# A change to a kernel

A Trainium2 kernel in raw Bass. Each change is traced through the code before it is run; then its result is given, and at the end why.

## The inputs

From the reference program:

~~~python
D_MODEL = 1024
BATCH = 1
SEQ = 256
DEPTH = 1
GRID_W = 64
NA_HEADS = 8
NA_HEAD_DIM = 64
NA_WIN_ROWS_MAX = 8
NA_WIN_COLS = 16
NA_WIDTH = NA_HEADS * NA_HEAD_DIM
MLA_HEADS = 8
MLA_Q_RANK = 256
MLA_KV_RANK = 128
MLA_NOPE_DIM = 64
MLA_ROPE_DIM = 32
MLA_V_DIM = 64
MLA_QK_DIM = MLA_NOPE_DIM + MLA_ROPE_DIM
MLA_WIDTH = MLA_HEADS * MLA_V_DIM
ROPE_THETA = 10000.0
ATTN_BLOCK = 128
IN_SPLITS = (NA_WIDTH, NA_WIDTH, NA_WIDTH, MLA_Q_RANK, MLA_KV_RANK, MLA_ROPE_DIM, D_MODEL, D_MODEL)
IN_COLS = 3 * NA_WIDTH + MLA_Q_RANK + MLA_KV_RANK + MLA_ROPE_DIM + 2 * D_MODEL
N_EXPERTS = 64
TOP_K = 8
N_GROUPS = 8
TOPK_GROUPS = 4
EXPERT_FF = 256
SHARED_FF = 256
ROUTED_SCALE = 2.5
MOE_CHUNK = 128
EPS = 1e-6
NEG_BIG = -1e30
DEPTH_2 = 2
CTX_LEN = 256
CHUNK = 128
A_HEADS = 4
A_HEAD_DIM = 128
A_W = A_HEADS * A_HEAD_DIM
B_GROUPS = 4
B_GROUP_DIM = 128
B_W = B_GROUPS * B_GROUP_DIM
AB_IN = 3 * A_W + 2 * B_W
AB_OUT = A_W + B_W
C_HEADS = 16
C_KV_HEADS = 4
C_HEAD_DIM = 64
def setup_inputs(seed=0):
    out = dict(first_inputs(seed))
    for name, value in second_inputs(seed + 1).items():
        if name != "x":
            out[name + "_2"] = value
    return out
def setup_inputs(seed=0):
    import zlib
    import numpy as np
    out = dict(_drawn_inputs(seed))
    spreads = {}
    factors = {'g_norm1': 8.0,
     'g_na_q': 8.0,
     'g_na_k': 8.0,
     'na_rpb': 8.0,
     'g_q_lat': 8.0,
     'w_uq': 3.748,
     'g_kv_lat': 8.0,
     'g_mla_q': 8.0,
     'g_mla_k': 8.0,
     'ctx_2': 4.189,
     'norm_g_2': 7.477,
     'ada_b_2': 3.0,
     'v_norm_g_2': 8.0,
     'spatial_b_2': 8.0,
     'sink_logit_2': 8.0,
     'final_g_2': 2.884}
    for name, (base, spread) in spreads.items():
        noise = np.random.default_rng([zlib.crc32(name.encode()), seed]).standard_normal(out[name].shape)
        drawn = base * np.exp(spread * noise) if base else spread * noise
        out[name] = __import__('jax').numpy.asarray(drawn.astype(out[name].dtype))
    for name, factor in factors.items():
        out[name] = (out[name] * factor).astype(out[name].dtype)
    return out
~~~

## The kernel

This version passes the check below. Parts that the changes do not touch are left out, as marked.

~~~python
from contextlib import ExitStack
import numpy as np
import concourse.bass as bass
from concourse import mybir
ALU = mybir.AluOpType
ACT = mybir.ActivationFunctionType
F32 = mybir.dt.float32
BF16 = mybir.dt.bfloat16
I32 = mybir.dt.int32
U32 = mybir.dt.uint32
AXX = mybir.AxisListType.X
P = 128
D = 1024
KT = D // P
T = 256
TT = T // P
E = 64
# ... lines 18 to 21 left out
SLOTS = 64
# ... lines 23 to 30 left out
EPS = 1e-6
# ... lines 32 to 38 stand in the diff
                b2=48, vg=4, fg=8, ebias=64, sink=16, sb=512)
def offsets(widths):
    at, out = 0, {}
# ... lines 42 to 44 left out
    return out, at
# ... lines 46 to 52 stand in the diff
        sems = {}
        def S(name):
            if name not in sems:
# ... lines 56 to 68 stand in the diff
        ones = sb("ones", [P, P])
        rstd = sb("rstd", [P, 512])
# ... lines 71 to 79 left out
        def cc(name, a=0, b=None):
            src, at = (cs, C_AT) if name in C_AT else (cs2, C2_AT)
            lo, hi = at[name]
            return src[:, lo + a:(hi if b is None else lo + b)]
        def vv(name, a=0, b=None):
            lo, hi = V_AT[name]
            return ve[:, lo + a:(hi if b is None else lo + b)]
# ... lines 87 to 97 left out
        braw = ar(14336, 8 * RUN, 8, RUN)
# ... lines 99 to 104 left out
        small = pT[:, :, :].rearrange("p a b -> p (a b)")
        hbf = arena[:, 0:3072].bitcast(BF16).rearrange("p (q t d) -> p q t d", q=3, t=2)
        htok = ar(3072, 1024, 2, 512)
# ... lines 108 to 116 left out
        shg = ar(12352, 512, 2, 256)
        shu = ar(12864, 512, 2, 256)
        small2 = pr[:, :, :].rearrange("p a b -> p (a b)")
# ... lines 120 to 131 left out
        lg = small[:, 0:128].rearrange("p (a b) -> p a b", a=2)
# ... lines 133 to 142 left out
        pos1 = small[:, 1224:1352].rearrange("p (a b) -> p a b", a=2)
# ... lines 144 to 149 stand in the diff
        smt = ar(11264, 1024, 2, 512)
# ... lines 151 to 160 left out
        outT = ar(0, 2048, 8, 256)
# ... lines 162 to 166 left out
        def full(eng, name):
            b, n = place[name]
            eng.wait_ge(psum_full[b], n + 1)
        def done(eng, name):
            b, n = place[name]
            eng.wait_ge(psum_done[b], n + 1)
        def bk(name):
            return bank[place[name][0]]
        def emptied(ins, name):
            ins.then_inc(psum_done[place[name][0]], 1)
        slab_in = [S(f"slab_in{k}") for k in range(RING)]
        slabs = []
        slab_end = []
# ... lines 180 to 191 left out
        def probs(kind, h):
            if kind == "c":
# ... lines 194 to 199 stand in the diff
        PAIR_USE = ("gu_half", "gu_full", "d_full")
# ... lines 201 to 203 left out
        def _(pe):
            mmul = nc.tensor.matmul
            def open_group(name, b):
                if uses[b]:
                    pe.wait_ge(psum_done[b], uses[b])
                place[name] = (b, uses[b])
                uses[b] += 1
                return bank[b]
            def close_group(ins, name):
                ins.then_inc(psum_full[place[name][0]], 1)
# ... lines 214 to 219 left out
                return ring[:, n % RING, :], n
# ... lines 221 to 246 stand in the diff
                    if squared:
                        pe.wait_ge(S(squared), k + 1)
                    mm = mmul(o[:, 0:n_tok], ones[:], hT[:, k, 0:n_tok] if src is None else src(k),
                              start=(k == 0), stop=(k == tiles - 1))
                close_group(mm, name)
            def h_tile(name, k):
                pe.wait_ge(S(name), (2 if name in ("h3", "h4") else 1) * (k + 1))
            def t_tiles(tag, src, n_tiles, b, n_tok, ready=None):
                w, n = take_slab(src)
                w = w.rearrange("p (k c) -> p k c", k=8)
                for t in range(n_tiles):
                    name = (tag, t)
                    o = open_group(name, b[t % len(b)])
                    for k in range(KT):
                        if ready and t == 0:
                            h_tile(ready, k)
                        mm = mmul(o[:, 0:n_tok], w[:, k, t * P:(t + 1) * P], hT[:, k, 0:n_tok],
                                  start=(k == 0), stop=(k == KT - 1))
                    close_group(mm, name)
                slab_end[n] = name
# ... lines 267 to 279 left out
            def attention(kind):
# ... lines 281 to 323 left out
# ... lines 324 to 329 stand in the diff
                    turn(2 * i + 1)
                    values(i)
# ... lines 332 to 343 stand in the diff
# ... lines 344 to 365 left out
            def gate_tiles(s):
                t_tiles(f"gt{s}", ("in", 8 + s), 2, [1, 2], 256)
# ... lines 368 to 374 stand in the diff
# ... lines 375 to 390 left out
            for t in range(2):
# ... lines 392 to 398 stand in the diff
                close_group(mmul(o[0:96, :], cs[0:96, C_AT["perm96"][0]:C_AT["perm96"][1]],
# ... lines 400 to 402 left out
# ... lines 403 to 421 stand in the diff
                wa, na = take_slab(("pna", half))
                wb, nb = take_slab(("pmla", half))
                for t in range(4):
                    d = 4 * half + t
                    for tag, w, y0, b in (("pn", wa, 0, 0), ("pm", wb, 4, 1)):
# ... lines 427 to 430 left out
# ... lines 431 to 461 stand in the diff
            mmul(o[:, 64:128], ones[:], mask[:, 0, :], start=True, stop=False)
# ... lines 463 to 510 left out
                    mm = nc.tensor.transpose(bank[B_D][:, P * f:P * f + P], hid[:, P * f:P * f + P], cc("ident"))
                for t in range(TT):
                    mm = nc.tensor.transpose(bank[B_D][:, 2 * P + P * t:3 * P + P * t], selg[:, t, :], cc("ident"))
# ... lines 514 to 551 left out
                    mm = nc.tensor.transpose(o[:, P * k:P * k + P], acc[:, g // 2, at:at + P], cc("ident"))
# ... lines 553 to 624 left out
        def _(sp):
            def load(n):
                slot = n % RING
                src = slabs[n]
# ... lines 629 to 635 stand in the diff
                load(n)
            def pair_slabs(m, experts):
                for j in range(PER_E):
# ... lines 639 to 641 left out
                    else:
                        sp.wait_ge(S(PAIR_USE[j]), m)
                    for u in range(UN):
                        sp.dma_start(ring[:, (exp0 + UN * j + u) % RING, :], exp_d[experts[u], j]).then_inc(S(f"item_in{u}{j}"), 16)
# ... lines 646 to 658 left out
            for n in range(exp0 + RING, len(slabs)):
                if n < after + RING:
                    sp.wait_ge(S(PAIR_USE[(n - exp0 - RING) // UN]), more + PAIRS)
# ... lines 662 to 665 left out
        def _(pool):
            g = nc.gpsimd
            g.memset(silc[:], 0.0).then_inc(S("silc_zero"), 1)
# ... lines 669 to 675 stand in the diff
                    pool.wait_ge(S("rope_tab"), 1)
                    for gg in range(4):
                        full(pool, ("qsw", gg))
                        for hh in range(2):
# ... lines 680 to 687 stand in the diff
                    r = braw[:, h, :]
# ... lines 689 to 691 left out
                    g.tensor_tensor(bmask[:, h % 2, 256 * t:256 * t + 256].rearrange("p (a b) -> p a b", a=4),
                                    rev, mb, ALU.add).then_inc(S("bias_made"), 1)
            pool.wait_ge(S("x1"), 1)
            pool.dma_start(cs2, consts2_d).then_inc(S("const2_in"), 16)
            pool.dma_start(spat, spat_d).then_inc(S("const2_in"), 16)
        @block.scalar
        def _(act):
            a = nc.scalar
            steps = [0]
            def link(ins):
                steps[0] += 1
                ins.then_inc(S("act_step"), 1)
# ... lines 704 to 739 stand in the diff
                        n = k * (cols // 256) + s
# ... lines 741 to 747 left out
            for s in range(4):
                for t in range(2):
# ... lines 750 to 753 left out
                    a.activation(sqt[:, j % 2, 0:256], bk((f"qk{s}", t))[:, 0:256], ACT.Square).then_inc(S("sq_qk"), 1)
# ... lines 755 to 759 left out
            for t in range(2):
                full(act, ("ql", t))
                full(act, ("qkn", 6 + t))
                a.activation(sqt[:, t, 0:256], bk(("ql", t))[:, 0:256], ACT.Square).then_inc(S("sq_ql"), 1)
                emptied(a.copy(lat[:, t, :], bk(("ql", t))[:, 0:256]), ("ql", t))
            full(act, "kvl")
            a.activation(sqt[:, 0, 256:512], bk("kvl")[:, 0:256], ACT.Square).then_inc(S("sq_kvl"), 1)
            emptied(a.copy(lat[:, 2, :], bk("kvl")[:, 0:256]), "kvl")
            full(act, "krot")
# ... lines 769 to 785 stand in the diff
            for gg in range(4):
                full(act, ("uk", gg))
                emptied(a.copy(km[0:64, 2 * gg:2 * gg + 2, :].rearrange("p a b -> p (a b)"), bk(("uk", gg))[0:64, :]), ("uk", gg))
# ... lines 789 to 795 stand in the diff
                if gg >= 2:
# ... lines 797 to 809 stand in the diff
                    for h in (2 * i, 2 * i + 1):
                        act.wait_ge(S(kind + "_negmax"), h + 1)
# ... lines 812 to 815 left out
                        for t in range(TT):
                            o = probs(kind, h)[:, nk * t:nk * t + nk]
                            src = bk((kind, "s", h))[:, 256 * t:256 * t + 256] if kind == "mla" else o
# ... lines 819 to 821 left out
                        if kind == "mla":
# ... lines 823 to 830 stand in the diff
                            emptied(a.copy(pT[:, h % 2, 512 * j:512 * j + 512], bk((kind, "t", h, j))[:, :]), (kind, "t", h, j))
            attention("na")
# ... lines 833 to 848 stand in the diff
            def gathered(n, u):
                act.wait_ge(S("g_full"), n + 1)
                a.copy(xg[:, u, :], bank[B_G][:, :]).then_inc(S("xg_copied"), 1)
            def pair(m):
                act.wait_ge(S("gu_full"), m + 1)
                a.activation(sgt, bank[B_GU][:, 0:FF], ACT.Silu).then_inc(S("silu_made"), 1)
# ... lines 855 to 858 left out
                a.copy(yo[:, 512:1024], bank[B_D + 1][:, :]).then_inc(S("y_copied"), 1)
# ... lines 860 to 911 left out
            for k in range(KT):
                act.wait_ge(S("y_out"), k + 1)
                act.dma_start(out_d[:, k, :], outT[:, k, :]).then_inc(S("stored_out"), 16)
            act.wait_ge(S("stored_out"), 16 * KT)
        @block.vector
        def _(dve):
# ... lines 918 to 924 left out
            def signal(name):
                signals[0] += 1
# ... lines 927 to 941 stand in the diff
# ... lines 942 to 944 left out
                link(v.reciprocal(dst[0:parts, 0:cols], dst[0:parts, 0:cols]))
# ... lines 946 to 956 stand in the diff
            link(v.tensor_scalar(an, pf, cc("invf")[0:96, :], None, ALU.mult))
# ... lines 958 to 969 left out
# ... lines 970 to 979 stand in the diff
# ... lines 980 to 1007 left out
            def normalise(kind, h, nk):
                mx = att[:, h % 4, :]
                link(v.reciprocal(mx[:, 4:6], mx[:, 4:6]))
                for t in range(TT):
                    o = probs(kind, h)[:, nk * t:nk * t + nk]
                    last = v.tensor_scalar(o, o, mx[:, 4 + t:5 + t], None, ALU.mult)
                last.then_inc(S(kind + "_probs"), 1)
# ... lines 1015 to 1026 stand in the diff
                rs = bc(rope_s[0:96, :], [0, 2], [1, 256])
# ... lines 1028 to 1034 left out
                v.tensor_tensor(q, q, t2, ALU.add).then_inc(S("m_in"), 1)
# ... lines 1036 to 1074 left out
                emptied(v.scalar_tensor_tensor(out=probs("na", h), in0=bk(("na", "s", h))[:, :], scalar=0.125,
                                               in1=bmask[:, h % 2, :], op0=ALU.mult, op1=ALU.add), ("na", "s", h))
                done(dve, ("na", "s", h))
                link(v.tensor_reduce(att[:, h % 4, 0:2], probs("na", h).rearrange("p (a b) -> p a b", a=2), AXX, ALU.max))
# ... lines 1079 to 1081 left out
            for i in range(4):
                for h in (2 * i, 2 * i + 1):
                    dve.wait_ge(S("na_exp"), h + 1)
                    normalise("na", h, 256)
# ... lines 1086 to 1092 stand in the diff
            def mla_scores(h):
                full(dve, ("mla", "s", h))
                link(v.tensor_reduce(att[:, h % 4, 0:2], bk(("mla", "s", h))[:, :].rearrange("p (a b) -> p a b", a=2), AXX, ALU.max))
# ... lines 1096 to 1098 left out
            for i in range(4):
                for h in (2 * i, 2 * i + 1):
                    done(dve, ("mla", "s", h))
                    normalise("mla", h, 256)
# ... lines 1103 to 1114 stand in the diff
                t1, t2 = sqt[:, d % 2, 0:256], sqt[:, d % 2, 256:512]
                emptied(v.tensor_tensor(t1, bk(("pn", d))[:, 0:256], sgate[:, d, :], ALU.mult), ("pn", d))
                emptied(v.tensor_tensor(t2, bk(("pm", d))[:, 0:256], sgate[:, 8 + d, :], ALU.mult), ("pm", d))
                done(dve, ("pn", d))
# ... lines 1119 to 1126 stand in the diff
            done(dve, ("wo", 6))
            done(dve, ("wo", 7))
            signal("x1")
# ... lines 1130 to 1137 stand in the diff
                    last = v.max(m8[:, t, g, :], sel[:, t, 8 * g:8 * g + 8])
# ... lines 1139 to 1147 left out
                last = v.tensor_tensor(cmpb[:, t], cmpb[:, t], cc("gtri").rearrange("p (a b) -> p a b", a=8), ALU.mult)
# ... lines 1149 to 1156 left out
            for t in range(TT):
                last = v.max(top[:, t, :], sel[:, t, :])
            link(last)
            for t in range(TT):
# ... lines 1161 to 1166 stand in the diff
            link(v.tensor_reduce(den[:, 2:4], gatx[:, :, 0:64], AXX, ALU.add))
            link(v.reciprocal(den[:, 2:4], den[:, 2:4]))
            for t in range(TT):
                last = v.tensor_scalar(gatx[:, t, 0:64], gatx[:, t, 0:64], den[:, 2 + t:3 + t], 2.5, ALU.mult, ALU.mult)
            link(last)
# ... lines 1172 to 1183 stand in the diff
                emptied(v.tensor_tensor(shu[:, t, :], bk(("shu", t))[:, 0:256], shg[:, t, :], ALU.mult), ("shu", t))
# ... lines 1185 to 1198 left out
                    last = v.tensor_scalar(selb[:, u, t, :], cc("iota"), posx[:, t, bass.ds(code, 1)], None, ALU.is_equal)
# ... lines 1200 to 1202 left out
                    last = v.tensor_scalar(selg[:, t, SLOTS * u:SLOTS * u + SLOTS], cc("iota"), posx[:, t, bass.ds(code, 1)],
                                           gatx[:, t, bass.ds(code, 1)], ALU.is_equal, ALU.mult)
# ... lines 1205 to 1259 left out
            for g in range(4):
                t, hf = g // 2, g % 2
                full(dve, ("ac", g))
                for k in range(4):
                    d = 4 * hf + k
                    last = residual(None, d, P * t, P * t + P, mod1[:, 40 + d:41 + d], src=bk(("ac", g))[:, P * k:P * k + P])
# ... lines 1266 to 1268 left out
            def gains(layer):
# ... lines 1270 to 1276 stand in the diff
            scale_tiles("h3", 512, lambda k, s: gs[:, k, s:s + 1])
# ... lines 1278 to 1286 left out
            for t in range(4):
                v.tensor_scalar(vtok[:, t, :], vtok[:, t, :], bn[:, t, 12:13], bn[:, t, 13:14],
                                ALU.subtract, ALU.mult).then_inc(S("v_norm"), 1)
# ... lines 1290 to 1361 left out
# ... lines 1362 to 1368 stand in the diff
# ... lines 1369 to 1372 left out
def shape_constants():
    c, c2 = np.zeros((P, C_W), np.float64), np.zeros((P, C2_W), np.float64)
    def put(name, a):
        to, (lo, hi) = (c, C_AT[name]) if name in C_AT else (c2, C2_AT[name])
        a = np.asarray(a, np.float64)
# ... lines 1378 to 1384 stand in the diff
# ... lines 1385 to 1394 left out
    put("iota", np.tile(np.arange(SLOTS), (P, 1)))
# ... lines 1396 to 1419 left out
def kernel(**inputs):
# ... lines 1421 to 1429 left out
    c2 = np.stack([cols(x["c_2"][0]), cols(x["c_ctx_2"])], 2).reshape(P, 16)
    vec = dict(c=cols(x["c"][0]), c2=c2, b_ada=cols(x["b_ada"][0]), g1=cols(x["g_norm1"][0]),
# ... lines 1432 to 1434 left out
               fg=cols(x["final_g_2"]), ebias=rows(x["e_bias"][0]), sb=rows(x["spatial_b_2"][0]))
# ... lines 1436 to 1442 stand in the diff
# ... lines 1443 to 1460 left out
    stream = np.concatenate([part[k] for k in SLAB_COUNTS], 0)
    gu = np.stack([x["w_exp_gate"][0], x["w_exp_up"][0]], 2).reshape(E, 2, 4, P, 2 * FF)
    gu = gu.transpose(0, 1, 3, 2, 4).reshape(E, 2, P, SLAB)
    dn = x["w_exp_down"][0].reshape(E, 2, P, D).transpose(0, 2, 1, 3).reshape(E, 1, P, SLAB)
# ... lines 1465 to 1471 stand in the diff
    arrays = {k: np.ascontiguousarray(v) for k, v in arrays.items()}
# ... lines 1473 to 1478 stand in the diff
~~~

## The check

Each version is built for the chip and then run in the instruction-level simulator with its race detector on. The run must end, and the outputs must be finite and agree with the reference within bounds. A version can fail by a data race, a semaphore race, a deadlock, NaN or inf, wrong values, a read of memory that it has not written, or a refusal by the build. The simulator fills memory that was never written with NaN and refuses most reads of bytes that still belong to an earlier tile.

## Change 1, to the kernel above

~~~diff
--- before.py
+++ after.py
@@ -32,7 +32,7 @@
 NEG = -1e30
 TWO_PI = 2 * np.pi
 RUN = 5 * 31 + 64
-C_WIDTHS = dict(fold=2, ident=P, bones=P, perm96=96, tri=P, iota=SLOTS, namask=64, invf=1, gtri=64,
+C_WIDTHS = dict(fold=32, fold64=64, ident=P, bones=P, perm96=96, tri=P, iota=SLOTS, namask=64, invf=1, gtri=64,
                 codes=(ROUNDS - 1) * E)
 C2_WIDTHS = dict(perm128=P, dft_c=256, dft_l=4 * 256, cos2=256, sin2=256, wmask=2 * 512)
 V_WIDTHS = dict(c=8, c2=16, b_ada=48, g1=8, gq=1, gk=1, gql=2, gkv=1, gmq=1, gmk=1, g2=8, ng2=16,
@@ -46,7 +46,7 @@
 C_AT, C_W = offsets(C_WIDTHS)
 C2_AT, C2_W = offsets(C2_WIDTHS)
 V_AT, V_W = offsets(V_WIDTHS)
-def build(nc, xT_d, consts_d, consts2_d, vecs_d, pos_d, rpb_d, spat_d, router_d, slabs_d, exp_d, out_d):
+def build(nc, x_d, ctx_d, consts_d, consts2_d, vecs_d, pos_d, rpb_d, spat_d, router_d, slabs_d, exp_d, out_d):
     with ExitStack() as ctx:
         def sb(name, shape, dt=F32):
             return ctx.enter_context(nc.sbuf_tensor(name, shape, dt))
@@ -56,13 +56,13 @@
                 sems[name] = ctx.enter_context(nc.semaphore(name))
             return sems[name]
         ring = sb("ring", [P, RING, SLAB])
-        xT = sb("resid", [P, KT, 2 * T])
+        xT = sb("resid", [P, 2, KT, T])
         hT = sb("hT", [P, KT, 2 * T])
         cs = sb("cs", [P, C_W])
         ve = sb("ve", [P, V_W])
-        silc = sb("silc", [P, 8, 32])
-        silc2 = sb("silc2", [P, 8, 32])
-        quarters = sb("quarters", [P, 2, 256])
+        silc = sb("silc", [P, 8, 47])
+        silc2 = sb("silc2", [P, 8, 54])
+        quarters = sb("quarters", [P, 256])
         mod1 = sb("mod1", [P, 48])
         mod2 = sb("mod2", [P, 48, 2])
         gs = sb("gs", [P, 8, 2])
@@ -144,6 +144,8 @@
         den = small[:, 1480:1484]
         wr = sb("wr", [P, 8, 64])
         mark = sb("mark", [1, 32])
+        mark2 = sb("mark2", [1, 1])
+        rtS = small2[:, 1600:1856]
         zT = ar(0, 8192, 16, 512)
         vtok = ar(8192, 2048, 4, 512)
         fa = ar(10240, 1024, 2, 512)
@@ -194,6 +196,11 @@
                 return ar(9216 + 1024 * (h % 4), 1024)
             return pr[:, (h % 4) // 2, 512 * (h % 2):512 * (h % 2) + 512]
         GATE_FILL = [("ada1", j) for j in range(8, 24)]
+        ADA_BATCHES = [("ada1", 0, 8), ("ada1", 8, 16), ("ada2", 0, 12), ("ada2", 12, 12)]
+        def ada_batch(which, j):
+            for n, (w, lo, count) in enumerate(ADA_BATCHES):
+                if w == which and lo <= j < lo + count:
+                    return n, j - lo
         FILL = {(kind, i): [("ada2", 3 * (4 * n + i) + j) for j in range(3)]
                 for n, kind in enumerate(("na", "mla")) for i in range(4)}
         B_G, B_GU, B_D = 4, 5, 6
@@ -221,26 +228,31 @@
             def ada_slab(which, j):
                 w, n = take_slab((which, j))
                 w = w.rearrange("p (k c) -> p k c", k=8)
-                name = (which, j, "quarters")
-                o = open_group(name, 6)
+                batch, r = ada_batch(which, j)
+                first, last = r == 0, r == ADA_BATCHES[batch][2] - 1
+                if first:
+                    open_group((batch, "quarters"), 6)
+                o = bk((batch, "quarters"))
+                at = 15 - r if which == "ada1" else 22 - 2 * r
                 for kk in range(2):
                     for g in range(4):
-                        mm = mmul(o[32 * g:32 * g + 32, 0:256], (silc if which == "ada1" else silc2)[:, 4 * kk + g, :],
-                                  w[:, 4 * kk + g, :], start=(kk == 0), stop=(kk == 1))
-                close_group(mm, name)
-                slab_end[n] = name
-                if ada_prev:
-                    ada_fold(*ada_prev.pop())
-                ada_prev.append((which, j))
-            ada_prev = []
-            def ada_fold(which, j):
-                done(pe, (which, j, "quarters"))
-                o = open_group((which, j), 7)
-                width = 1 if which == "ada1" else 2
+                        mm = mmul(o[32 * g:32 * g + 32, 0:256], (silc if which == "ada1" else silc2)[:, 4 * kk + g, at:at + 32],
+                                  w[:, 4 * kk + g, :], start=first and kk == 0, stop=last and kk == 1)
+                    if kk == 1:
+                        if last:
+                            close_group(mm, (batch, "quarters"))
+                            slab_end[n] = (batch, "quarters")
+                        else:
+                            ada_reads[0] += 1
+                            mm.then_inc(S("ada_read"), 1)
+                            slab_end[n] = ("ada_read", ada_reads[0])
+            ada_reads = [0]
+            def ada_fold(batch):
+                done(pe, (batch, "quarters"))
+                o = open_group((batch, "columns"), 7)
                 for t in range(2):
-                    mm = mmul(o[:, t * width:(t + 1) * width], quarters[:, j % 2, t * P:(t + 1) * P], cc("fold", 0, width),
-                              start=True, stop=True)
-                close_group(mm, (which, j))
+                    mm = mmul(o[:, 32 * t:32 * t + 32], quarters[:, t * P:(t + 1) * P], cc("fold"), start=True, stop=True)
+                close_group(mm, (batch, "columns"))
             def rms_sums(name, b, n_tok, tiles=KT, src=None, squared=None):
                 o = open_group(name, b)
                 for k in range(tiles):
@@ -324,6 +336,8 @@
                 for i in range(n_heads // 2):
                     if 2 * i + 2 < n_heads:
                         scores(i + 1)
+                    if kind in ("na", "mla") and i == 0:
+                        ada_fold(1 if kind == "na" else 2)
                     for f in FILL.get((kind, i), []):
                         ada_slab(*f)
                     turn(2 * i)
@@ -332,12 +346,10 @@
             pe.wait_ge(S("ones_set"), 1)
             rms_sums("sum1", 0, 256, squared="sq1")
             pe.wait_ge(S("silu_c"), 1)
-            pe.wait_ge(S("const_in"), 48)
             for j in range(8):
                 ada_slab("ada1", j)
-            ada_fold(*ada_prev.pop())
-            pe.wait_ge(S("ones_set"), 1)
-            pe.wait_ge(S("const_in"), 48)
+            pe.wait_ge(S("const_in"), 32)
+            ada_fold(0)
             for s in range(4):
                 t_tiles(f"qk{s}", ("in", s), 2, [1, 2], 256, ready="h1" if s == 0 else None)
                 for t in range(2):
@@ -368,7 +380,6 @@
                 for f in GATE_FILL[2 * s:2 * s + 2]:
                     ada_slab(*f)
             gate_tiles(0)
-            gate_tiles(1)
             pe.wait_ge(S("qln"), 2)
             w, n = take_slab(("uq", 0))
             w = w[:, 0:1536].rearrange("p (k c) -> p k c", k=2)
@@ -392,7 +403,7 @@
                 o = open_group(("uv", t), 1 + t % 2)
                 close_group(mmul(o[:, :], lat[:, 2, t * P:(t + 1) * P], w[:, 512:1024], start=True, stop=True), ("uv", t))
             slab_end[n] = ("uv", 1)
-            gate_tiles(2)
+            gate_tiles(1)
             for g in range(4):
                 done(pe, ("uq", g))
                 o = open_group(("qsw", g), 1 + g % 2)
@@ -403,19 +414,18 @@
             o = open_group("ksw", 3)
             close_group(mmul(o[0:96, 0:256], cs[0:96, C_AT["perm96"][0]:C_AT["perm96"][1]], lat[0:96, 3, :],
                              start=True, stop=True), "ksw")
+            gate_tiles(2)
             gate_tiles(3)
-            gate_tiles(4)
             for g in range(8):
                 pe.wait_ge(S("sq_m"), g + 1)
                 o = open_group(("msum", g), 1 + g % 2)
                 close_group(mmul(o[0:96, :], ones[0:96, 0:96], sqt[0:96, g % 2, :], start=True, stop=True), ("msum", g))
-            for s in range(5, 8):
+            for s in range(4, 8):
                 gate_tiles(s)
-            ada_fold(*ada_prev.pop())
             pe.wait_ge(S("qk_ready"), 8)
             attention("na")
             attention("mla")
-            ada_fold(*ada_prev.pop())
+            ada_fold(3)
             done(pe, ("na", "o", 3))
             done(pe, ("mla", "o", 3))
             for half in range(2):
@@ -431,31 +441,48 @@
                         close_group(mm, (tag, d))
                 slab_end[na] = slab_end[nb] = ("pm", d)
             pe.wait_ge(S("merged"), 8)
+            o2sum = open_group("sum2", 0)
+            def sum2(k):
+                pe.wait_ge(S("sq2"), k + 1)
+                return mmul(o2sum[:, 0:256], ones[:], hT[:, k, 0:256], start=(k == 0), stop=(k == KT - 1))
             for s in range(4):
                 w, n = take_slab(("out", s))
                 w = w.rearrange("p (k c) -> p k c", k=8)
                 for t in range(2):
-                    o = open_group(("wo", 2 * s + t), 4 + t)
+                    d = 2 * s + t
+                    o = open_group(("wo", d), 4 + t)
                     for k in range(KT):
                         mm = mmul(o[:, 0:256], w[:, k, t * P:(t + 1) * P], merged[:, k, :], start=(k == 0), stop=(k == KT - 1))
-                    close_group(mm, ("wo", 2 * s + t))
+                    close_group(mm, ("wo", d))
+                    if d:
+                        sum2(d - 1)
                 slab_end[n] = ("wo", 2 * s + 1)
-            rms_sums("sum2", 0, 256, squared="sq2")
+            close_group(sum2(KT - 1), "sum2")
+            pe.wait_ge(S("router_in"), 16)
+            o = open_group("rtT", 6)
+            for k in range(KT):
+                h_tile("h2", k)
+                lo = 64 * (k % 2)
+                mm = mmul(o[lo:lo + 64, 0:256], wr[:, k, :], hT[:, k, 0:256], start=(k < 2), stop=(k >= KT - 2))
+            close_group(mm, "rtT")
+            for g in range(2):
+                o = open_group(("tk", g), 1 + g)
+                for k in range(4):
+                    mm = nc.tensor.transpose(o[:, P * k:P * k + P], hT[:, 4 * g + k, 0:P], cc("ident"))
+                close_group(mm, ("tk", g))
+            done(pe, "rtT")
+            o = open_group("rt", 7)
             for t in range(TT):
-                o = open_group(("rt", t), 6)
-                for k in range(KT):
-                    if t == 0:
-                        h_tile("h2", k)
-                    mm = mmul(o[:, 0:64], hT[:, k, t * P:(t + 1) * P], wr[:, k, :], start=(k == 0), stop=(k == KT - 1))
-                close_group(mm, ("rt", t))
-            for g in range(4):
-                o = open_group(("tk", g), 1 + g % 2)
+                mm = mmul(o[:, 64 * t:64 * t + 64], rtS[:, t * P:(t + 1) * P], cc("fold64"), start=True, stop=True)
+            close_group(mm, "rt")
+            for g in range(2, 4):
+                o = open_group(("tk", g), 3 + g % 2)
                 for k in range(4):
                     mm = nc.tensor.transpose(o[:, P * k:P * k + P],
                                              hT[:, 4 * (g % 2) + k, (g // 2) * P:(g // 2) * P + P], cc("ident"))
                 close_group(mm, ("tk", g))
-            t_tiles("shg", ("shg", 0), 2, [3, 4], 256)
-            t_tiles("shu", ("shu", 0), 2, [3, 4], 256)
+            t_tiles("shg", ("shg", 0), 2, [0, 5], 256)
+            t_tiles("shu", ("shu", 0), 2, [0, 5], 256)
             pe.wait_ge(S("mask"), 1)
             o = open_group("pos", 7)
             mmul(o[:, 0:64], cc("tri"), mask[:, 0, :], start=True, stop=True)
@@ -629,7 +656,11 @@
                 w = slabs_d[slabs_at[src[0]] + src[1]]
                 sp.dma_start(ring[:, slot, :], w).then_inc(slab_in[slot], 16)
             def slab_read(n):
-                full(sp, slab_end[n])
+                if slab_end[n][0] == "ada_read":
+                    sp.wait_ge(S("ada_read"), slab_end[n][1])
+                else:
+                    full(sp, slab_end[n])
+            sp.dma_start(xT[:, 0, :, :], x_d).then_inc(S("x_in"), 16)
             for n in range(exp0):
                 if n >= RING:
                     slab_read(n - RING)
@@ -669,7 +700,7 @@
             g.memset(silc2[:], 0.0).then_inc(S("silc_zero"), 1)
             g.memset(ones[:], 1.0).then_inc(S("ones_set"), 1)
             g.memset(lat[0:64, 3, :], 0.0).then_inc(S("kr_zero"), 1)
-            pool.wait_ge(S("const_in"), 48)
+            pool.wait_ge(S("const_in"), 32)
             pool.wait_ge(S("bias_in"), 32)
             for h in range(8):
                 if h == 2:
@@ -680,8 +711,6 @@
                             v = qm[0:96, 2 * gg + hh, :]
                             last = g.tensor_tensor(v, v, rope_c[0:96, :], ALU.mult)
                         last.then_inc(S("q_cos"), 1)
-                    done(pool, GATE_FILL[-1])
-                    g.tensor_tensor(mod1[:, 16:48], mod1[:, 16:48], vv("b_ada", 16, 48), ALU.add).then_inc(S("mod1_made"), 1)
                 if h >= 2:
                     done(pool, ("na", "s", h - 2))
                 for t in range(TT):
@@ -704,36 +733,34 @@
                 act.wait_ge(S("act_step"), steps[0])
             act.dma_start(ve[:], vecs_d).then_inc(S("vec_in"), 16)
             act.dma_start(cs[:], consts_d).then_inc(S("const_in"), 16)
-            act.dma_start(xT[:, :, 0:T], xT_d[:, :, 0:T]).then_inc(S("x_in"), 16)
             act.dma_start(stat[0:96, 0:256].bitcast(I32), pos_d).then_inc(S("const_in"), 16)
-            act.dma_start(wr[:], router_d).then_inc(S("const_in"), 16)
-            for r in range(2):
-                src = bass.AP(rpb_d.tensor, (5 - r) * 31 - 48, [[1, 64], [15 * 31, 8], [1, RUN]])
-                act.dma_start(braw[64 * r:64 * r + 64, :, :], src).then_inc(S("bias_in"), 16)
             act.wait_ge(S("vec_in"), 16)
             act.wait_ge(S("silc_zero"), 2)
-            a.activation(silc[:, :, 0], vv("c"), ACT.Silu)
-            a.activation(silc2[:, :, 0:2], vv("c2").rearrange("p (a b) -> p a b", a=8), ACT.Silu).then_inc(S("silu_c"), 1)
+            a.activation(silc[:, :, 15], vv("c"), ACT.Silu)
+            a.activation(silc2[:, :, 22:24], vv("c2").rearrange("p (a b) -> p a b", a=8), ACT.Silu).then_inc(S("silu_c"), 1)
             act.wait_ge(S("x_in"), 16)
             for k in range(KT):
-                a.activation(hT[:, k, 0:256], xT[:, k, 0:256], ACT.Square).then_inc(S("sq1"), 1)
-            def ada_quarters(which, j):
-                name = (which, j, "quarters")
-                full(act, name)
-                emptied(a.copy(quarters[:, j % 2, :], bk(name)[:, 0:256]), name)
-            def ada_columns(which, j):
-                full(act, (which, j))
-                emptied(a.copy(mod1[:, 2 * j:2 * j + 2], bk((which, j))[:, 0:2]), (which, j))
+                a.activation(hT[:, k, 0:256], xT[:, 0, k, :], ACT.Square).then_inc(S("sq1"), 1)
+            def ada_quarters(batch):
+                full(act, (batch, "quarters"))
+                if batch:
+                    full(act, (batch - 1, "columns"))
+                emptied(a.copy(quarters[:], bk((batch, "quarters"))[:, 0:256]), (batch, "quarters"))
             def root(n, src, tag, cols, parts=P):
                 act.wait_ge(S(tag + "_ms"), n)
                 a.activation(src[0:parts, 0:cols], src[0:parts, 0:cols], ACT.Sqrt).then_inc(S(tag + "_rt"), 1)
             root(1, rstd, "n1", 256)
-            for j in range(8):
-                ada_quarters("ada1", j)
+            ada_quarters(0)
+            for r in range(2):
+                src = bass.AP(rpb_d.tensor, (5 - r) * 31 - 48, [[1, 64], [15 * 31, 8], [1, RUN]])
+                act.dma_start(braw[64 * r:64 * r + 64, :, :], src).then_inc(S("bias_in"), 16)
+            act.dma_start(wr[:], router_d).then_inc(S("router_in"), 16)
             def squares(tag, cols, residual):
                 for k in range(KT):
                     done(act, residual(k))
-                    a.activation(hT[:, k, 0:cols], xT[:, k, 0:cols], ACT.Square).then_inc(S(tag), 1)
+                    sets = cols // T
+                    a.activation(hT[:, k, 0:cols].rearrange("p (a b) -> p a b", a=sets), xT[:, 0:sets, k, :],
+                                 ACT.Square).then_inc(S(tag), 1)
             def shifts(tag, cols, shift):
                 for k in range(KT):
                     for s in range(cols // 256):
@@ -769,17 +796,12 @@
             emptied(a.copy(lat[64:96, 3, :], bk("krot")[64:96, 0:256]), "krot")
             root(1, stat, "lt", 512)
             root(1, pr[:, :, :].rearrange("p a b -> p (a b)"), "qk", 2048)
-            act.dma_start(xT[:, :, T:2 * T], xT_d[:, :, T:2 * T]).then_inc(S("ctx_in"), 16)
+            act.dma_start(xT[:, 1, :, :], ctx_d).then_inc(S("ctx_in"), 16)
             def gate_tiles(s):
                 for t in range(2):
                     full(act, (f"gt{s}", t))
                     emptied(a.activation(sgate[:, 2 * s + t, :], bk((f"gt{s}", t))[:, 0:256], ACT.Sigmoid), (f"gt{s}", t))
-                for f in (2 * s, 2 * s + 1):
-                    ada_quarters(*GATE_FILL[f])
-                    if f:
-                        ada_columns(*GATE_FILL[f - 1])
             gate_tiles(0)
-            gate_tiles(1)
             for gg in range(4):
                 full(act, ("uq", gg))
                 emptied(a.copy(qm[0:96, 2 * gg:2 * gg + 2, :].rearrange("p a b -> p (a b)"), bk(("uq", gg))[0:96, :]), ("uq", gg))
@@ -789,7 +811,7 @@
             for t in range(2):
                 full(act, ("uv", t))
                 emptied(a.copy(vm[:, t, :], bk(("uv", t))[:, :]), ("uv", t))
-            for s in (2, 3, 4):
+            for s in (1, 2, 3):
                 gate_tiles(s)
             for gg in range(8):
                 act.wait_ge(S("m_in"), gg + 1)
@@ -797,13 +819,12 @@
                     full(act, ("msum", gg - 2))
                 v = (qm if gg < 4 else km)[0:96, 2 * (gg % 4):2 * (gg % 4) + 2, :].rearrange("p a b -> p (a b)")
                 a.activation(sqt[0:96, gg % 2, :], v, ACT.Square).then_inc(S("sq_m"), 1)
-            gate_tiles(5)
             act.wait_ge(S("mq_ms"), 1)
             a.activation(varq, varq, ACT.Sqrt).then_inc(S("mq_rt"), 1)
             root(1, pT[:, :, :].rearrange("p a b -> p (a b)"), "mk", 2048, 96)
-            gate_tiles(6)
-            gate_tiles(7)
-            ada_columns(*GATE_FILL[-1])
+            for s in (4, 5, 6, 7):
+                gate_tiles(s)
+            ada_quarters(1)
             def attention(kind):
                 n_heads, _, nk = KINDS[kind]
                 for i in range(n_heads // 2):
@@ -823,8 +844,8 @@
                             emptied(ins, (kind, "s", h))
                         else:
                             ins.then_inc(S(kind + "_exp"), 1)
-                    for f in FILL.get((kind, i), []):
-                        ada_quarters(*f)
+                    if kind in ("na", "mla") and i == 3:
+                        ada_quarters(2 if kind == "na" else 3)
                     for h in (2 * i, 2 * i + 1):
                         for j in range(nk // 256):
                             full(act, (kind, "t", h, j))
@@ -833,16 +854,26 @@
             attention("mla")
             squares("sq2", 256, lambda k: ("wo", k))
             root(1, rstd, "n2", 256)
+            a.activation(mark2[0:1, 0:1], vv("c")[0:1, 0:1], ACT.Sigmoid)
             shifts("h2", 256, lambda k, s: mod1[:, 24 + k:25 + k])
-            for t in range(TT):
-                full(act, ("rt", t))
-                emptied(a.activation(lg[:, t, :], bk(("rt", t))[:, 0:64], ACT.Sigmoid), ("rt", t))
-            for gg in range(4):
-                w0, t = 512 * (gg % 2), gg // 2
+            full(act, "rtT")
+            emptied(a.copy(rtS, bk("rtT")[:, 0:256]), "rtT")
+            def first_part(gg):
                 full(act, ("tk", gg))
-                a.copy(hbf[:, 0, t, w0:w0 + 512], bk(("tk", gg))[:, :]).then_inc(S("part_a"), 1)
+                a.copy(hbf[:, 0, gg // 2, 512 * (gg % 2):512 * (gg % 2) + 512], bk(("tk", gg))[:, :]).then_inc(S("part_a"), 1)
+            def second_part(gg):
                 act.wait_ge(S("rest_a"), gg + 1)
-                a.copy(hbf[:, 1, t, w0:w0 + 512], htok[:, gg % 2, :]).then_inc(S("part_b"), 1)
+                a.copy(hbf[:, 1, gg // 2, 512 * (gg % 2):512 * (gg % 2) + 512], htok[:, gg % 2, :]).then_inc(S("part_b"), 1)
+            first_part(0)
+            first_part(1)
+            full(act, "rt")
+            emptied(a.activation(small[:, 0:128], bk("rt")[:, 0:128], ACT.Sigmoid), "rt")
+            second_part(0)
+            second_part(1)
+            first_part(2)
+            first_part(3)
+            second_part(2)
+            second_part(3)
             for t in range(2):
                 full(act, ("shg", t))
                 emptied(a.activation(shg[:, t, :], bk(("shg", t))[:, 0:256], ACT.Silu), ("shg", t))
@@ -927,15 +958,21 @@
                 v.tensor_copy(mark[0:1, signals[0]:signals[0] + 1], mark[0:1, 0:1]).then_inc(S(name), 1)
             def bc(ap, *dims):
                 return bass.AP(ap.tensor, ap.offset, [list(ap.ap[0])] + [list(d) for d in dims])
-            def ada(which, j):
-                full(dve, (which, j))
-                o = bk((which, j))
+            def ada(batch):
+                which, lo, count = ADA_BATCHES[batch]
+                full(dve, (batch, "columns"))
+                o = bk((batch, "columns"))
                 if which == "ada1":
-                    emptied(v.tensor_tensor(mod1[:, 2 * j:2 * j + 2], o[:, 0:2], vv("b_ada", 2 * j, 2 * j + 2), ALU.add), (which, j))
+                    m = mod1[:, 2 * lo:2 * lo + 2 * count].rearrange("p (a b) -> p a b", b=2)
+                    b = vv("b_ada", 2 * lo, 2 * lo + 2 * count).rearrange("p (a b) -> p a b", b=2)
+                    emptied(v.tensor_tensor(m, bc(o[:, :], [1, count], [32, 2]), b, ALU.add), (batch, "columns"))
                 else:
-                    b = vv("b2", 2 * j, 2 * j + 2)
-                    emptied(v.tensor_tensor(mod2[:, 2 * j:2 * j + 2, :], o[:, 0:4].rearrange("p (a b) -> p a b", a=2),
-                                            bc(b, [1, 2], [0, 2]), ALU.add), (which, j))
+                    for t in range(2):
+                        m = mod2[:, 2 * lo:2 * lo + 2 * count, :].rearrange("p (a b) c -> p a b c", b=2)[:, :, t, :]
+                        b = vv("b2", 2 * lo + t, 2 * lo + t + 1)
+                        last = v.tensor_tensor(m, bc(o[:, 32 * t:32 * t + 32], [2, count], [1, 2]),
+                                               bc(b, [2, count], [0, 2]), ALU.add)
+                    emptied(last, (batch, "columns"))
             def rms(tag, name, width, cols, dst, parts=P):
                 full(dve, name)
                 emptied(v.tensor_scalar(dst[0:parts, 0:cols], bk(name)[0:parts, 0:cols], 1.0 / width, EPS, ALU.mult, ALU.add), name)
@@ -946,11 +983,11 @@
             def scale_tiles(tag, cols, gain):
                 for k in range(KT):
                     for s in range(cols // 256):
-                        v.scalar_tensor_tensor(out=hT[:, k, 256 * s:256 * s + 256], in0=xT[:, k, 256 * s:256 * s + 256],
+                        v.scalar_tensor_tensor(out=hT[:, k, 256 * s:256 * s + 256], in0=xT[:, s, k, :],
                                                scalar=gain(k, s), in1=rstd[:, 256 * s:256 * s + 256],
                                                op0=ALU.mult, op1=ALU.mult).then_inc(S(tag + "_scaled"), 1)
             link(v.memset(mark[:], 0.0))
-            dve.wait_ge(S("const_in"), 48)
+            dve.wait_ge(S("const_in"), 32)
             pf, an, tn = pr[0:96, 0, 0:256], pr[0:96, 0, 256:512], pr[0:96, 0, 512:768]
             sn, co = sqt[0:96, 0, 0:256], sqt[0:96, 1, 0:256]
             link(v.tensor_copy(pf, stat[0:96, 0:256].bitcast(I32)))
@@ -970,10 +1007,8 @@
             link(v.tensor_tensor(an, an, tn, ALU.add))
             v.tensor_scalar(co, an, LIM, -LIM, ALU.min, ALU.max).then_inc(S("angle"), 1)
             rms("n1", "sum1", D, 256, rstd)
-            for j in range(8):
-                ada("ada1", j)
-            done(dve, ("ada1", 6))
-            done(dve, ("ada1", 7))
+            ada(0)
+            done(dve, (0, "columns"))
             link(v.scalar_tensor_tensor(out=gs[:, :, 0], in0=mod1[:, 8:16], scalar=1.0, in1=vv("g1"), op0=ALU.add, op1=ALU.mult))
             scale_tiles("h1", 256, lambda k, s: gs[:, k, 0:1])
             for j in range(8):
@@ -1015,12 +1050,6 @@
             def pair_out(kind, i, dst):
                 full(dve, (kind, "o", i))
                 emptied(v.tensor_copy(dst, bk((kind, "o", i))[:, 0:256]), (kind, "o", i))
-            ada_prev = [None]
-            def ada_folds(key):
-                for f in FILL[key]:
-                    if ada_prev[0]:
-                        ada(*ada_prev[0])
-                    ada_prev[0] = f
             for gg in range(4):
                 full(dve, ("qsw", gg))
                 t2 = pT[0:96, gg % 2, 0:512]
@@ -1086,7 +1115,8 @@
                 if i < 3:
                     na_scores(2 * i + 2)
                     na_scores(2 * i + 3)
-                ada_folds(("na", i))
+                if i == 0:
+                    ada(1)
                 if i >= 1:
                     pair_out("na", i - 1, yT[:, i - 1, :])
             pair_out("na", 3, yT[:, 3, :])
@@ -1103,12 +1133,13 @@
                 if i < 3:
                     mla_scores(2 * i + 2)
                     mla_scores(2 * i + 3)
-                ada_folds(("mla", i))
+                if i == 0:
+                    ada(2)
                 if i >= 1:
                     pair_out("mla", i - 1, yT[:, 4 + i - 1, :])
-            ada(*ada_prev[0])
+            ada(3)
             pair_out("mla", 3, yT[:, 7, :])
-            dve.wait_ge(S("mod1_made"), 1)
+            done(dve, (1, "columns"))
             for d in range(8):
                 full(dve, ("pn", d))
                 full(dve, ("pm", d))
@@ -1119,8 +1150,9 @@
                 done(dve, ("pm", d))
                 v.tensor_tensor(merged[:, d, :], t1, t2, ALU.add).then_inc(S("merged"), 1)
             def residual(name, d, lo, hi, gate, src=None):
-                return v.scalar_tensor_tensor(out=xT[:, d, lo:hi], in0=bk(name)[:, lo:hi] if src is None else src, scalar=gate,
-                                              in1=xT[:, d, lo:hi], op0=ALU.mult, op1=ALU.add)
+                at = xT[:, lo // T, d, lo % T:lo % T + hi - lo]
+                return v.scalar_tensor_tensor(out=at, in0=bk(name)[:, lo:hi] if src is None else src, scalar=gate,
+                                              in1=at, op0=ALU.mult, op1=ALU.add)
             for d in range(8):
                 full(dve, ("wo", d))
                 emptied(residual(("wo", d), d, 0, 256, mod1[:, 16 + d:17 + d]), ("wo", d))
@@ -1130,8 +1162,17 @@
             link(v.scalar_tensor_tensor(out=gs[:, :, 0], in0=mod1[:, 32:40], scalar=1.0, in1=vv("g2"), op0=ALU.add, op1=ALU.mult))
             rms("n2", "sum2", D, 256, rstd)
             scale_tiles("h2", 256, lambda k, s: gs[:, k, 0:1])
-            for t in range(TT):
-                done(dve, ("rt", t))
+            def rest_of(gg):
+                dve.wait_ge(S("part_a"), gg + 1)
+                v.tensor_tensor(htok[:, gg % 2, :], bk(("tk", gg))[:, :], hbf[:, 0, gg // 2, 512 * (gg % 2):512 * (gg % 2) + 512],
+                                ALU.subtract).then_inc(S("rest_a"), 1)
+            def third_part(gg):
+                dve.wait_ge(S("part_b"), gg + 1)
+                at = hbf[:, :, gg // 2, 512 * (gg % 2):512 * (gg % 2) + 512]
+                emptied(v.tensor_tensor(at[:, 2, :], htok[:, gg % 2, :], at[:, 1, :], ALU.subtract), ("tk", gg))
+            rest_of(0)
+            rest_of(1)
+            done(dve, "rt")
             link(v.tensor_tensor(sel, lg, bc(vv("ebias"), [0, 2], [1, 64]), ALU.add))
             for t in range(TT):
                 for g in range(GROUPS):
@@ -1161,6 +1202,12 @@
                 last = v.match_replace(out=rep[:, t, :], in_to_replace=top[:, t, :], in_values=sel[:, t, :], imm_value=-3e38)
             link(last)
             v.tensor_tensor(mask, rep, sel, ALU.not_equal).then_inc(S("mask"), 1)
+            for gg in range(2):
+                third_part(gg)
+                done(dve, ("tk", gg))
+                rest_of(gg + 2)
+            third_part(2)
+            third_part(3)
             dve.wait_ge(S("mask"), 1)
             link(v.memset(gatx, 0.0))
             link(v.tensor_tensor(gatx[:, :, 0:64], lg, mask, ALU.mult))
@@ -1172,12 +1219,6 @@
             for t in range(TT):
                 v.tensor_copy(gatx[:, t, E:NONE].rearrange("p (a b) -> p a b", a=ROUNDS - 1), bc(gatx[:, t, 0:64], [0, ROUNDS - 1], [1, 64]))
             v.memset(yo[:, 0:256], 0.0).then_inc(S("zeros"), 1)
-            for gg in range(4):
-                w0, t = 512 * (gg % 2), gg // 2
-                dve.wait_ge(S("part_a"), gg + 1)
-                v.tensor_tensor(htok[:, gg % 2, :], bk(("tk", gg))[:, :], hbf[:, 0, t, w0:w0 + 512], ALU.subtract).then_inc(S("rest_a"), 1)
-                dve.wait_ge(S("part_b"), gg + 1)
-                emptied(v.tensor_tensor(hbf[:, 2, t, w0:w0 + 512], htok[:, gg % 2, :], hbf[:, 1, t, w0:w0 + 512], ALU.subtract), ("tk", gg))
             for t in range(2):
                 full(dve, ("shu", t))
                 done(dve, ("shg", t))
@@ -1270,7 +1311,8 @@
                 g = vv("ng2", 8 * layer, 8 * layer + 8)
                 link(v.scalar_tensor_tensor(out=gs[:, :, :], in0=mod2[:, 24 * layer + 8:24 * layer + 16, :], scalar=1.0,
                                             in1=bc(g, [1, 8], [0, 2]), op0=ALU.add, op1=ALU.mult))
-            done(dve, ("ada2", 23))
+            done(dve, (2, "columns"))
+            done(dve, (3, "columns"))
             dve.wait_ge(S("const2_in"), 32)
             gains(0)
             rms("n3", "sum3", D, 512, rstd)
@@ -1362,7 +1404,7 @@
             done(dve, ("oc", 7))
             rms("n5", "sum5", D, 256, rstd)
             for k in range(KT):
-                v.scalar_tensor_tensor(out=outT[:, k, :], in0=xT[:, k, 0:256], scalar=vv("fg", k, k + 1), in1=rstd[:, 0:256],
+                v.scalar_tensor_tensor(out=outT[:, k, :], in0=xT[:, 0, k, :], scalar=vv("fg", k, k + 1), in1=rstd[:, 0:256],
                                        op0=ALU.mult, op1=ALU.mult).then_inc(S("y_out"), 1)
 SLAB_COUNTS = dict(ada1=24, ada2=24, uq=1, ukv=1, pna=2, pmla=2, out=4, shg=1, shu=1, shd=1, ab=10, oab=4, cin=10, oc=4)
 SLAB_COUNTS["in"] = 16
@@ -1378,7 +1420,8 @@
         to[:a.shape[0], lo:hi] = a.reshape(a.shape[0], -1)
     i = np.arange(P)
     put("ident", np.eye(P))
-    put("fold", np.stack([i % 32 == 0, i % 32 == 1], 1))
+    put("fold", (i[:, None] % 32) == np.arange(32)[None, :])
+    put("fold64", (i[:, None] % 64) == np.arange(64)[None, :])
     put("bones", (i[:, None] // 64) == (i[None, :] // 64))
     m = np.zeros((96, 96))
     for r in range(16):
@@ -1436,7 +1479,7 @@
     order = np.array([8 * (j // 8) + 4 * (j % 2) + (j % 8) // 2 for j in range(16)])
     vec["sink"] = rows(x["sink_logit_2"][0][order])
     vecs = np.concatenate([vec[k] for k in V_WIDTHS], 1)
-    xT = np.concatenate([x["x"][0], x["ctx_2"][0]], 0).reshape(512, 8, P).transpose(2, 1, 0)
+    by_feature = lambda a: a.reshape(T, 8, P).transpose(2, 1, 0)
     def slab8(w):
         return w.reshape(8, P, -1, 256).transpose(2, 1, 0, 3).reshape(-1, P, SLAB)
     def slabk(w, k):
@@ -1465,7 +1508,7 @@
     experts = np.concatenate([gu, dn], 1)
     consts, consts2 = shape_constants()
     arrays = dict(
-        xT=xT, consts=consts, consts2=consts2, vecs=vecs, positions=np.broadcast_to(x["positions"], (96, T)),
+        x=by_feature(x["x"][0]), ctx=by_feature(x["ctx_2"][0]), consts=consts, consts2=consts2, vecs=vecs, positions=np.broadcast_to(x["positions"], (96, T)),
         rpb=x["na_rpb"][0][:, :, ::-1],
         spatial=x["spatial_w_2"][0].transpose(2, 0, 1), router=x["w_router"][0].reshape(8, P, E).transpose(1, 0, 2),
         stream=stream, experts=experts)
@@ -1473,6 +1516,6 @@
     nc = bacc.Bacc("TRN2", target_bir_lowering=False, num_devices=1)
     t = {k: nc.dram_tensor(k, v.shape, mybir.dt.from_np(v.dtype), kind="ExternalInput").ap() for k, v in arrays.items()}
     out = nc.dram_tensor("out", (P, KT, T), F32, kind="ExternalOutput").ap()
-    build(nc, t["xT"], t["consts"], t["consts2"], t["vecs"], t["positions"], t["rpb"], t["spatial"], t["router"], t["stream"], t["experts"], out)
+    build(nc, t["x"], t["ctx"], t["consts"], t["consts2"], t["vecs"], t["positions"], t["rpb"], t["spatial"], t["router"], t["stream"], t["experts"], out)
     r = run(nc, [arrays], core_ids=[0])
     return np.ascontiguousarray(r.results[0]["out"].transpose(2, 1, 0)).reshape(1, T, D)
~~~

### Trace

1. Hunks in order.
- Constants: `fold` 2 to 32 columns, new `fold64`.
- Tensors: `xT` becomes `[P, 2, KT, T]`; `silc` 47 wide, `silc2` 54; `quarters` single; new `mark2`, and `rtS` inside `pr`.
- `ADA_BATCHES`: four batches, each accumulating on bank 6 and folded on bank 7; new semaphore `ada_read`.
- PE: folds in the attention loops, gate tiles reordered, `sum2` interleaved with `wo`, router transposed (`rtT` bank 6, `rt` bank 7), `tk` on banks 1 to 4, `shg`/`shu` on banks 0 and 5.
- SP: loads x, waits on `ada_read`. Pool: the `mod1` addition goes; `const_in` 48 to 32.
- ACT: rpb and router DMAs move; quarters per batch; `tk` parts interleaved.
- DVE: `ada(batch)`, new `xT` indices, three-part split around the router. Host: `x` and `ctx` separate.

2. Does the sliding window put each slab in its own row? For ada1, `at = 15 - r`, and the vector sits at column 15, so it falls in window column r. With r=0 the window is 15..46 (width 47); r=7 gives 8..39; r=15 gives 0..31. For ada2, `at = 22 - 2 * r`: r=0 gives 22..53 (width 54), r=11 gives 0..31, columns 2r and 2r+1. The other columns come from `g.memset(silc2[:], 0.0)` and its neighbour, and ACT waits `silc_zero` 2. The products are therefore exact zeros elsewhere.

3. Do the PSUM flags preserve the sums? `start=first and kk == 0` fires for four g, each at `o[32 * g:32 * g + 32]`, one quadrant each. The Trainium skill's PSUM page says a first matmul clears bits over the bank in the quadrants it writes. Later slabs add without clearing. Batch 0 has r=0..7, batch 1 r=0..15, batches 2 and 3 r=0..11; only the last closes. No printed group opens bank 6 inside a batch; the attention groups' banks are left out.

4. Fold and indices. `quarters[:, t*P...]` against `fold` (i%32 equals column) sums the four quadrants into `o[:, 32t + r]`. For ada1, `bc(o, [1, count], [32, 2])` pairs column r, half t with `mod1[2lo + 2r + t]`. For batch 1 this is 16..47. For ada2, `[2, count], [1, 2]` reads 32t+2a+c into `mod2[2lo + 2a + t, c]`, and the bias view starts at `2*lo + t`, step 2. At batch 3, a=11, t=1: index 47. All match. The second fold's start comes after the first half is complete, so cleared bits alter no data.

5. Is the single `quarters` overwritten before its fold has read it? `full(act, (batch - 1, "columns"))` precedes each copy except the first. PE folds after `done(pe, (batch, "quarters"))`. Order closes it.

6. Can the batches deadlock? Batch 1 closes in gate 7; ACT copies it after gates 4..7 and before attention; PE folds at na i=0 after `scores(1)`; DVE reads it after `na_scores(3)`. Batch 2 closes at na i=3 before `turn(6)`; ACT copies it there, after the exps and before the turned copies. Fold 2 at mla i=0 precedes the slab that reopens bank 6. Batch 3 is copied at mla i=3 and folded after attention. Each wait points backwards.

7. Ring slots: a slab inside a batch has `("ada_read", count)`, incremented on g=3 of kk=1. The TensorE page says matmuls complete in program order, so all eight reads are finished. Only PE increments it. The last slab uses `psum_full[6]`. String-valued ends also survive the `[0]` test.

8. Moved waits. `const_in` now gets cs and positions, 16 each: 32. The router uses `router_in`, awaited before `rtT`. Pool still waits `bias_in` 32, now fed after `ada_quarters(0)`, which needs nothing from pool but the memsets. `mod1_made` had guarded 16..47; `done(dve, (1, "columns"))` stands before the first use as a residual gate. ACT's `mod1[24+k]` shift follows DVE's `h2` scaling. For mod2, batches 2 and 3 are both awaited before `gains(0)`.

9. Gate reorder. PE: 0, uq..uv, 1, qsw, ksw, 2, 3, msum, 4..7. ACT: 0, uq, uk, uv, 1, 2, 3, squares, roots, 4..7. While ACT waits for `mq_ms`, PE has already issued every msum group, whose emptying does not need gates 4..7. No cycle shows.

10. `xT`: `residual` with lo=128 gives set 0, columns 128..255; lo=256, hi=512 would give set 1, columns 0..255. `squares` with 256 columns uses a=1, with 512 a=2. Host arrays are (128, 8, 256), matching `xT[:, 0, :, :]`. ACT waits `x_in` 16.

11. `sum2`: after wo(d) PE waits `sq2` ≥ d, which needs residual d-1, already closable; the last call needs 8. DVE overwrites `hT` only after `full(dve, "sum2")`.

12. Router. Even k writes partitions 0..63, odd k 64..127; starts at k=0 and 1 hit separate quadrants. `rtS` is [128, 256], and `fold64` adds the two halves. `done(pe, "rtT")` orders the copy before the read. `rtS` occupies 1600..1855 of `pr`'s 2048 columns; other `small2` names are left out, so overlap cannot be settled. `lg` is `small[:, 0:128]`, as the sigmoid writes.

13. The `tk` pipeline. Could `rest_of(2)` overwrite `htok[0]` too soon? `third_part(0)` waits `part_b` 1, so ACT has read it; `done(dve, ("tk", 0))` waits for the DVE read. ACT needs `part_a` only from itself, then `rest_a` 3 and 4 after DVE's mask. DVE's mask needs only `rt`. No cycle.

14. Banks 4 and 5 are next used by the expert loop. DVE issues `third_part(3)` and the shu products ahead of `selb`, and waits `done(dve, ("shg", t))`. VectorE is FIFO, so work fed by `selb` follows those reads. The exact PE wait is in left-out lines.

15. Space: constants +376 bytes, `silc` +480, `silc2` +704, `quarters` -1024: about half a KiB per partition; the total cannot be formed.

16. Forecast: no fault follows from the printed lines. The riskiest new access is the reused `htok` slot, closed by the `part_b` wait and `done(dve, ("tk", gg))`. Residual risk is hidden overlap at `rtS` or a hidden user of bank 6. A pass is expected.

Verdict before the run: it passes the check (chance of passing: 80 in 100).

### Result

The version passed the check. It also gave the right result on a Trainium2 chip.

## Why change 1 passed

A near version read memory that it had not written, or went out of bounds:

~~~text
RuntimeError: Attempt to read data for sbuf tensor mark2 (id: 26) accessed memory that's uninitialized
~~~

From that version to this one:

~~~diff
--- before.py
+++ after.py
@@ -855,5 +855,5 @@
             squares("sq2", 256, lambda k: ("wo", k))
             root(1, rstd, "n2", 256)
-            a.activation(mark2[0:1, 0:1], mark2[0:1, 0:1], ACT.Sigmoid)
+            a.activation(mark2[0:1, 0:1], vv("c")[0:1, 0:1], ACT.Sigmoid)
             shifts("h2", 256, lambda k, s: mod1[:, 24 + k:25 + k])
             full(act, "rtT")
~~~

The easiest place to break is the dummy activation after `root(1, rstd, "n2", 256)`. Its destination is the new `mark2 = sb("mark2", [1, 1])`, and no other printed line writes or reads that tensor. The input is therefore what matters.

Here the input is `vv("c")[0:1, 0:1]`, a slice of `ve`. ScalarE itself issues `act.dma_start(ve[:], vecs_d).then_inc(S("vec_in"), 16)` and then runs `act.wait_ge(S("vec_in"), 16)`, before the first `Silu` and long before this line. The skill's DMA page states that the full 16 means all data has landed, so the one element read is written and ordered.

The near version used `mark2` as its own input. Its message names `sbuf tensor mark2` as accessed while uninitialized, and the only line that differs is this activation. The deciding rule comes from the message and the stated check: a float activation, such as this one, may not read bytes never written, even when the result is unused. The line's purpose is likely to bring in the Sigmoid table early, since `Sqrt` precedes it and the router `Sigmoid` follows.

The batched sums hold because only the first slab of a batch starts with `start=first and kk == 0`, and `quarters` is copied again only after `full(act, (batch - 1, "columns"))`.

The trace in hindsight. Steps 2 to 7 decided the ada part and steps 12 and 13 the router; their window, index and fold counts recount correctly. The access that the near run broke on was not traced: step 1 only lists `mark2`, and no step asks who writes its input.

Step 13 is false in "ACT needs `part_a` only from itself": no printed ACT line waits on `part_a`. ACT increments it, and DVE waits with `dve.wait_ge(S("part_a"), gg + 1)`. Its "DVE's mask needs only `rt`" is false too: `rest_of(0)` and `rest_of(1)` stand before `done(dve, "rt")` on the same in-order engine, so the mask also waits for `part_a` 1 and 2. The absence of a cycle still stands, since ACT issues `first_part(0)` and `first_part(1)` before it waits for `rt`.

Step 9 overstates in "PE has already issued every msum group": by its wait for `mq_ms`, ACT has waited only for groups 0 to 5 with `full(act, ("msum", gg - 2))`. Groups 6 and 7 still stand before gates 4 to 7 in PE's order, which is what the argument needs.

Steps 3, 12, 14 and 15 rested partly on left-out lines: users of bank 6, other `small2` names, the expert loop's wait and the space total. For this program, the pass and the right result on the chip show no failure from them.

To carry over. When a change adds a dummy activation on a new scratch tensor, check that its input names bytes already written and awaited on that engine.
